# Exchange of the weight-residual and activation-residual subtractions between VectorE and GpSimd in the value phase of the PEER layers

A Trainium2 kernel in raw Bass, reviewed for correctness before it was run.

## The reference

~~~python
import math
import jax, jax.numpy as jnp
from jax import lax
import numpy as np
D_MODEL = 1024
BATCH = 1
SEQ = 512
DEPTH = 2
DEC_BATCH = 8
DEC_SEQ = 1
PAST_LEN = 2048
PAGE_SIZE = 128
N_MIXERS = 2
N_GMLP = (DEPTH + 1) // 2
N_ATT = DEPTH // 2
CHUNK = 128
GMLP_WIDTH = 2 * D_MODEL
GMLP_GROUPS = 8
GMLP_GROUP_DIM = GMLP_WIDTH // GMLP_GROUPS
N_HEADS = 16
HEAD_DIM = D_MODEL // N_HEADS
N_KV_HEADS = 4
GROUP = N_HEADS // N_KV_HEADS
IDX_HEADS = 8
IDX_DIM = 64
TOPK_MAX = 256
Q_BLOCK = 128
ROPE_THETA = 10000.0
IDX_SCALE = (IDX_DIM ** -0.5) * (IDX_HEADS ** -0.5)
ATT_SIZES = (N_HEADS * HEAD_DIM, N_KV_HEADS * HEAD_DIM, N_KV_HEADS * HEAD_DIM,
             IDX_HEADS * IDX_DIM, IDX_DIM, IDX_HEADS)
ATT_PROJ = sum(ATT_SIZES)
PEER_HEADS = 8
N_KEYS = 128
N_EXPERTS = N_KEYS * N_KEYS
PEER_TOPK = 16
PEER_KEY_DIM = 256
PEER_HALF = PEER_KEY_DIM // 2
PEER_BLOCK = 128
EPS = 1e-6
kernel_name = "gmlp_dsa_peer_hybrid_step"
def _rms(x, g):
    xf = x.astype(jnp.float32)
    y = xf * lax.rsqrt(jnp.mean(xf * xf, axis=-1, keepdims=True) + EPS)
    return (y * g.astype(jnp.float32)).astype(x.dtype)
def _rope(x, pos):
    half = x.shape[-1] // 2
    inv = jnp.exp(-math.log(ROPE_THETA) * jnp.arange(half, dtype=jnp.float32) / half)
    ang = pos.astype(jnp.float32)[:, None] * inv[None, :]
    cos = jnp.cos(ang)[:, None, :]
    sin = jnp.sin(ang)[:, None, :]
    xf = x.astype(jnp.float32)
    x1, x2 = xf[..., :half], xf[..., half:]
    return jnp.concatenate([x1 * cos - x2 * sin, x2 * cos + x1 * sin], axis=-1).astype(x.dtype)
def _gmlp_mix(h, w_in, v_g, w_s, b_s, w_out):
    B, T, _ = h.shape
    uv = h @ w_in
    u, v = uv[..., :GMLP_WIDTH], uv[..., GMLP_WIDTH:]
    v = _rms(v, v_g)
    n_chunks = -(-T // CHUNK)
    pad = n_chunks * CHUNK - T
    vp = jnp.pad(v, ((0, 0), (0, pad), (0, 0))).reshape(B, n_chunks, CHUNK, GMLP_GROUPS, GMLP_GROUP_DIM)
    causal = jnp.tril(jnp.ones((CHUNK, CHUNK), dtype=bool))
    ws = jnp.where(causal, w_s, 0)
    mixed = jnp.einsum('gts,bcsgd->bctgd', ws, vp) + b_s.T[None, None, :, :, None]
    mixed = mixed.reshape(B, n_chunks * CHUNK, GMLP_WIDTH)[:, :T]
    return (u * mixed) @ w_out, v
def _att_project(h, w_in, qn_g, kn_g, ikn_g, pos):
    B, T, _ = h.shape
    p = h @ w_in
    splits = [int(s) for s in np.cumsum(ATT_SIZES)[:-1]]
    q, k, v, qi, ki, wi = jnp.split(p, splits, axis=-1)
    q = _rope(_rms(q.reshape(B, T, N_HEADS, HEAD_DIM), qn_g), pos)
    k = _rope(_rms(k.reshape(B, T, N_KV_HEADS, HEAD_DIM), kn_g), pos)
    v = v.reshape(B, T, N_KV_HEADS, HEAD_DIM)
    qi = _rope(qi.reshape(B, T, IDX_HEADS, IDX_DIM), pos)
    ki = _rope(_rms(ki, ikn_g)[:, :, None, :], pos)[:, :, 0]
    return q, k, v, qi, ki, wi
def _sparse_attend(q, qi, wi, ki_all, q_pos, n_keep, gather_kv):
    B, Tq = q.shape[0], q.shape[1]
    s = jax.nn.relu(jnp.einsum('bthd,bsd->bths', qi, ki_all))
    score = jnp.einsum('bths,bth->bts', s, wi).astype(jnp.float32) * IDX_SCALE
    key_pos = jnp.arange(ki_all.shape[1])
    admissible = key_pos[None, :] <= q_pos[:, None]
    score = jnp.where(admissible[None], score, -jnp.inf)
    _, idx = lax.top_k(score, n_keep)
    sel_ok = idx <= q_pos[None, :, None]
    k_sel, v_sel = gather_kv(idx)
    qg = q.reshape(B, Tq, N_KV_HEADS, GROUP, HEAD_DIM)
    logits = jnp.einsum('bthgd,btnhd->bthgn', qg, k_sel).astype(jnp.float32) * (HEAD_DIM ** -0.5)
    logits = jnp.where(sel_ok[:, :, None, None, :], logits, -jnp.inf)
    prob = jax.nn.softmax(logits, axis=-1).astype(v_sel.dtype)
    o = jnp.einsum('bthgn,btnhd->bthgd', prob, v_sel)
    return o.reshape(B, Tq, N_HEADS * HEAD_DIM)
def _take_rows(a, idx):
    return jax.vmap(lambda ab, ib: ab[ib])(a, idx)
def _att_prompt(h, w_in, qn_g, kn_g, ikn_g, w_out):
    B, S, _ = h.shape
    pos = jnp.arange(S)
    q, k, v, qi, ki, wi = _att_project(h, w_in, qn_g, kn_g, ikn_g, pos)
    n_keep = min(TOPK_MAX, S // 4)
    nb = S // Q_BLOCK
    def gather(idx):
        return _take_rows(k, idx), _take_rows(v, idx)
    def blocks(a):
        return a.reshape((B, nb, Q_BLOCK) + a.shape[2:]).swapaxes(0, 1)
    def one_block(args):
        qb, qib, wib, posb = args
        return _sparse_attend(qb, qib, wib, ki, posb, n_keep, gather)
    o = lax.map(one_block, (blocks(q), blocks(qi), blocks(wi), pos.reshape(nb, Q_BLOCK)))
    o = o.swapaxes(0, 1).reshape(B, S, N_HEADS * HEAD_DIM)
    return o @ w_out, k, v, ki
def _att_sample(h, ck, cv, cik, page_table, w_in, qn_g, kn_g, ikn_g, w_out):
    B, T, _ = h.shape
    pos = PAST_LEN + jnp.arange(T)
    q, k, v, qi, ki, wi = _att_project(h, w_in, qn_g, kn_g, ikn_g, pos)
    n_pages = PAST_LEN // PAGE_SIZE
    ki_past = cik[page_table].reshape(B, n_pages * PAGE_SIZE, IDX_DIM)
    ki_all = jnp.concatenate([ki_past, ki], axis=1)
    n_keep = min(TOPK_MAX, (PAST_LEN + T) // 4)
    def gather(idx):
        is_new = (idx >= PAST_LEN)[..., None, None]
        past = jnp.minimum(idx, PAST_LEN - 1)
        phys = jnp.take_along_axis(page_table, (past // PAGE_SIZE).reshape(B, -1), axis=1).reshape(idx.shape)
        off = past % PAGE_SIZE
        new = jnp.clip(idx - PAST_LEN, 0, T - 1)
        k_sel = jnp.where(is_new, _take_rows(k, new), ck[phys, off])
        v_sel = jnp.where(is_new, _take_rows(v, new), cv[phys, off])
        return k_sel, v_sel
    o = _sparse_attend(q, qi, wi, ki_all, pos, n_keep, gather)
    return o @ w_out, k, v, ki
def _peer(h, w_q, sub_k1, sub_k2, expert_u, expert_v):
    shape = h.shape
    x = h.reshape(-1, D_MODEL)
    n = x.shape[0]
    nb = -(-n // PEER_BLOCK)
    xp = jnp.pad(x, ((0, nb * PEER_BLOCK - n), (0, 0))).reshape(nb, PEER_BLOCK, D_MODEL)
    def one_block(xb):
        q = (xb @ w_q).reshape(PEER_BLOCK, PEER_HEADS, 2, PEER_HALF)
        s1 = jnp.einsum('thd,kd->thk', q[:, :, 0], sub_k1).astype(jnp.float32)
        s2 = jnp.einsum('thd,kd->thk', q[:, :, 1], sub_k2).astype(jnp.float32)
        v1, i1 = lax.top_k(s1, PEER_TOPK)
        v2, i2 = lax.top_k(s2, PEER_TOPK)
        cand = (v1[..., :, None] + v2[..., None, :]).reshape(PEER_BLOCK, PEER_HEADS, PEER_TOPK * PEER_TOPK)
        cand_idx = (i1[..., :, None] * N_KEYS + i2[..., None, :]).reshape(PEER_BLOCK, PEER_HEADS, PEER_TOPK * PEER_TOPK)
        top_s, top_pos = lax.top_k(cand, PEER_TOPK)
        eidx = jnp.take_along_axis(cand_idx, top_pos, axis=-1)
        gate = jax.nn.softmax(top_s, axis=-1)
        u = expert_u[eidx]
        act = jax.nn.gelu(jnp.einsum('thkd,td->thk', u, xb))
        vv = expert_v[eidx]
        return jnp.einsum('thk,thkd->td', (gate * act).astype(vv.dtype), vv)
    y = lax.map(one_block, xp).reshape(-1, D_MODEL)[:n]
    return y.reshape(shape)
def setup_inputs(seed: int = 0) -> dict:
    key = jax.random.key(seed)
    ks = jax.random.split(key, 24)
    n_pages = PAST_LEN // PAGE_SIZE
    n_used = DEC_BATCH * n_pages
    n_pool = (5 * n_used + 3) // 4
    f32 = jnp.float32
    def nrm(k, shape, scale):
        return jax.random.normal(k, shape, f32) * scale
    def gain(k, shape):
        return 1.0 + 0.02 * jax.random.normal(k, shape, f32)
    page_table = jax.random.permutation(ks[0], n_pool)[:n_used].reshape(DEC_BATCH, n_pages).astype(jnp.int32)
    return {
        "x_prompt": nrm(ks[1], (BATCH, SEQ, D_MODEL), 1.0),
        "x_sample": nrm(ks[2], (DEC_BATCH, DEC_SEQ, D_MODEL), 1.0),
        "cache_k": nrm(ks[3], (N_ATT, n_pool, PAGE_SIZE, N_KV_HEADS, HEAD_DIM), 1.0),
        "cache_v": nrm(ks[4], (N_ATT, n_pool, PAGE_SIZE, N_KV_HEADS, HEAD_DIM), 1.0),
        "cache_idx_k": nrm(ks[5], (N_ATT, n_pool, PAGE_SIZE, IDX_DIM), 1.0),
        "page_table": page_table,
        "norm_mix_g": gain(ks[6], (DEPTH, D_MODEL)),
        "norm_ffn_g": gain(ks[7], (DEPTH, D_MODEL)),
        "gmlp_w_in": nrm(ks[8], (N_GMLP, D_MODEL, 2 * GMLP_WIDTH), D_MODEL ** -0.5),
        "gmlp_v_g": gain(ks[9], (N_GMLP, GMLP_WIDTH)),
        "gmlp_w_s": nrm(ks[10], (N_GMLP, GMLP_GROUPS, CHUNK, CHUNK), CHUNK ** -0.5),
        "gmlp_b_s": gain(ks[11], (N_GMLP, GMLP_GROUPS, CHUNK)),
        "gmlp_w_out": nrm(ks[12], (N_GMLP, GMLP_WIDTH, D_MODEL), 0.5 * GMLP_WIDTH ** -0.5),
        "att_w_in": nrm(ks[13], (N_ATT, D_MODEL, ATT_PROJ), D_MODEL ** -0.5),
        "att_q_norm_g": gain(ks[14], (N_ATT, HEAD_DIM)),
        "att_k_norm_g": gain(ks[15], (N_ATT, HEAD_DIM)),
        "att_idx_k_norm_g": gain(ks[16], (N_ATT, IDX_DIM)),
        "att_w_out": nrm(ks[17], (N_ATT, N_HEADS * HEAD_DIM, D_MODEL), (N_HEADS * HEAD_DIM) ** -0.5),
        "peer_w_q": nrm(ks[18], (DEPTH, D_MODEL, PEER_HEADS * PEER_KEY_DIM), D_MODEL ** -0.5),
        "peer_sub_k1": nrm(ks[19], (DEPTH, N_KEYS, PEER_HALF), PEER_HALF ** -0.5),
        "peer_sub_k2": nrm(ks[20], (DEPTH, N_KEYS, PEER_HALF), PEER_HALF ** -0.5),
        "peer_u": nrm(ks[21], (DEPTH, N_EXPERTS, D_MODEL), D_MODEL ** -0.5),
        "peer_v": nrm(ks[22], (DEPTH, N_EXPERTS, D_MODEL), 0.1),
    }
def reference(x_prompt, x_sample, cache_k, cache_v, cache_idx_k, page_table,
              norm_mix_g, norm_ffn_g,
              gmlp_w_in, gmlp_v_g, gmlp_w_s, gmlp_b_s, gmlp_w_out,
              att_w_in, att_q_norm_g, att_k_norm_g, att_idx_k_norm_g, att_w_out,
              peer_w_q, peer_sub_k1, peer_sub_k2, peer_u, peer_v):
    xp, xs = x_prompt, x_sample
    kp_l, vp_l, ip_l, ks_l, vs_l, is_l, cv_l = [], [], [], [], [], [], []
    for layer in range(DEPTH):
        a = layer // N_MIXERS
        hp = _rms(xp, norm_mix_g[layer])
        hs = _rms(xs, norm_mix_g[layer])
        if layer % N_MIXERS == 0:
            op, _ = _gmlp_mix(hp, gmlp_w_in[a], gmlp_v_g[a], gmlp_w_s[a], gmlp_b_s[a], gmlp_w_out[a])
            os_, v_rows = _gmlp_mix(hs, gmlp_w_in[a], gmlp_v_g[a], gmlp_w_s[a], gmlp_b_s[a], gmlp_w_out[a])
            cv_l.append(v_rows)
        else:
            op, kp, vp, ip = _att_prompt(hp, att_w_in[a], att_q_norm_g[a], att_k_norm_g[a],
                                         att_idx_k_norm_g[a], att_w_out[a])
            os_, ksm, vsm, ism = _att_sample(hs, cache_k[a], cache_v[a], cache_idx_k[a], page_table,
                                             att_w_in[a], att_q_norm_g[a], att_k_norm_g[a],
                                             att_idx_k_norm_g[a], att_w_out[a])
            kp_l.append(kp); vp_l.append(vp); ip_l.append(ip)
            ks_l.append(ksm); vs_l.append(vsm); is_l.append(ism)
        xp = xp + op
        xs = xs + os_
        xp = xp + _peer(_rms(xp, norm_ffn_g[layer]), peer_w_q[layer], peer_sub_k1[layer],
                        peer_sub_k2[layer], peer_u[layer], peer_v[layer])
        xs = xs + _peer(_rms(xs, norm_ffn_g[layer]), peer_w_q[layer], peer_sub_k1[layer],
                        peer_sub_k2[layer], peer_u[layer], peer_v[layer])
    new_k_prompt = jnp.stack(kp_l)
    new_v_prompt = jnp.stack(vp_l)
    new_idx_k_prompt = jnp.stack(ip_l)
    new_k_sample = jnp.stack(ks_l)
    new_v_sample = jnp.stack(vs_l)
    new_idx_k_sample = jnp.stack(is_l)
    new_chunk_v_sample = jnp.stack(cv_l)
    return (xp, xs, new_k_prompt, new_v_prompt, new_idx_k_prompt,
            new_k_sample, new_v_sample, new_idx_k_sample, new_chunk_v_sample)
_drawn_inputs = setup_inputs
def setup_inputs(seed=0):
    import zlib
    import numpy as np
    out = dict(_drawn_inputs(seed))
    spreads = {}
    factors = {'norm_ffn_g': 4.304,
     'gmlp_v_g': 2.776,
     'gmlp_b_s': 3.549,
     'att_q_norm_g': 8.0,
     'att_k_norm_g': 2.892}
    for name, (base, spread) in spreads.items():
        noise = np.random.default_rng([zlib.crc32(name.encode()), seed]).standard_normal(out[name].shape)
        drawn = base * np.exp(spread * noise) if base else spread * noise
        out[name] = __import__('jax').numpy.asarray(drawn.astype(out[name].dtype))
    for name, factor in factors.items():
        out[name] = (out[name] * factor).astype(out[name].dtype)
    return out
~~~

## The kernel before

This version passed the check below.

Parts that the change does not touch are left out, as marked.

~~~python
import math
from contextlib import ExitStack
import numpy as np
import concourse.bass as bass
from concourse import mybir
F32 = mybir.dt.float32
F32R = mybir.dt.float32r
BF16 = mybir.dt.bfloat16
U32 = mybir.dt.uint32
I32 = mybir.dt.int32
ALU = mybir.AluOpType
ACT = mybir.ActivationFunctionType
AX = mybir.AxisListType.X
P = 128
D = 1024
KC = D // P
TP, TS = 512, 8
T = TP + TS
HT = T // 2
NB = 5
BLOCK = [(b * P, P) for b in range(4)] + [(TP, TS)]
EPS = 1e-6
WIDTH = 2 * D
VT = WIDTH // P
GROUPS = 8
NHEAD, NKV, HD, IH = 16, 4, 64, 8
PH, NK, TOPK = 8, 128, 16
HTN = 2 * PH
SLOTS = PH * TOPK
TG = 16
ND = 448
NSG = (TP - ND) // TG
NG = ND // TG
NDB = TP // P
SR = PH * TS
RB = 4
GRP = 8
LOW = -3.0e38
PHASES = [("v_in", VT), ("u_in", VT), ("w_out", VT), ("q0", HTN), ("s0", NK), ("y0", NK),
          ("att", 20), ("ao", 8), ("q1", HTN), ("s1", NK), ("y1", NK)]
BASE = {}
N_SLABS = 0
# ... lines 43 to 45 left out
LEN = dict(PHASES)
DVE_TILES = {}
# ... lines 48 to 51 left out
MIX_AFTER = [[]] * 4 + [[0], [1], [2], [3], [4], [5], [6, 7], [8], [9, 10], [11, 12], [13], [14, 15]]
ACT_TILES = {"s0": 0, "s1": NK}
# ... lines 54 to 59 left out
OUTS = {"yT": (P, KC, T), "chunk_v": (TS, WIDTH), "kT": (HD, NKV, T), "vT": (P, 2, T), "kiT": (HD, T)}
TILES = [("ki", 0), ("wi", 0)] + [("qi", j) for j in range(4)] + [("k", j) for j in range(NKV)] + [
    ("q", j) for j in range(8)] + [("v", j) for j in range(2)]
NORMED = {"ki": 2, "k": 1, "q": 0}
ROPED = {"ki", "k", "q", "qi"}
PAST, PAGES, NPOOL = 2048, 16, 160
SK = PAST + 1
UNIT = 4
NU = PAGES // UNIT
UK = UNIT * P
IDX_SCALE = (HD ** -0.5) * (IH ** -0.5)
KEEP_P, KEEP_S = 128, 256
LANES = P // TS
ITEMS = 4 * NHEAD
DIGITS = 32 // 4 + 3
STEPS = NU * TS
OUT = -1.0e30
def build(nc, a, outs, layers=2):
    LAST_L = layers - 1
    stop_slab = N_SLABS if layers == 2 else BASE["att"]
    es = ExitStack()
    with es:
        def sem(name):
            return es.enter_context(nc.semaphore(name))
        START = 16512
# ... lines 85 to 180 left out
        HG = TG // 2
# ... lines 182 to 287 left out
        acc = es.enter_context(nc.psum_tensor("acc", [P, 2, 2, 512], F32))
        misc = es.enter_context(nc.psum_tensor("misc", [P, 4, 512], F32))
        act_d = [nc.dram_tensor(f"act_d{l}", [NK, P, ND], F32).ap() for l in range(2)]
        gate_d = [nc.dram_tensor(f"gate_d{l}", [NG, P, NK, TG], F32).ap() for l in range(2)]
        route_d = [nc.dram_tensor(f"route_d{l}", [NSG, TG, 3, PH, TOPK], F32).ap() for l in range(2)]
# ... lines 293 to 353 left out
        TAIL = 2 * TOPK - 8
        Y_FIRST = 2 * TOPK - TAIL
        STEPS_OF = [min(P, ND - b * P) // HG for b in range(NDB)]
        N_CONST = 10
        N_ATT = 13
        @block.sync
        def _(sp):
            def load(n, r):
                sp.dma_start(raw[r][:], a["slabs"][n].rearrange("p (c m) -> p c m", c=KC)).then_inc(
                    raw_loaded[r], 16)
            sp.dma_start(x[:], a["xT"]).then_inc(x_loaded, 16)
            for r in range(4):
                load(r, r)
            def next_load(q, r):
                sp.wait_ge(hi_done, q * 4 + (r - 3))
                sp.wait_ge(lo_done, q * 4 + (r - 3))
                load(q * 4 + r, r)
            def loads(first, last):
# ... lines 372 to 374 left out
            def peer_loads(l, last):
# ... lines 376 to 378 left out
                def step(q, r):
                    next_load(q + (q0 + 1), r)
                    n = q * 4 + r
                    sp.wait_ge(acc_free_act, n + (l * NK + 3))
                    sp.dma_start(act_d[l][n], gelu[:, r % 2, :]).then_inc(act_stored[r % 2], 16)
                def steps(count):
# ... lines 385 to 436 left out
        def _(pe):
            def slab(n, r, par, m_hi, m_lo, start=True, stop=True, free=None, made=None):
                pe.wait_ge(hi_done, n + 1)
                pe.wait_ge(lo_done, n + 1)
                if free is not None:
                    pe.wait_ge(*free)
                for c in range(KC):
                    if made is not None:
                        made(c)
                    for w, m in ((w_hi[r], m_hi), (w_hi[r], m_lo), (w_lo[r], m_hi)):
                        for half in range(2):
                            last = pe.matmul(acc[:, par, half, 0:HT], w[:, c, :],
                                             m(c)[:, half * HT:(half + 1) * HT],
                                             start=start and c == 0 and w is w_hi[r] and m is m_hi,
                                             stop=stop and c == KC - 1 and w is w_lo[r])
                last.then_inc(slab_done, 1)
            def dense(n, r, par, m_hi, m_lo, free, made=None):
                pe.wait_ge(hi_done, n + 1)
                pe.wait_ge(lo_done, n + 1)
                pe.wait_ge(*free)
                for c in range(KC):
                    for w, m in ((w_hi[r], m_hi), (w_hi[r], m_lo), (w_lo[r], m_hi)):
                        last = pe.matmul(acc[:, 0, par, 0:ND], w[:, c, :], m(c)[:, 0:ND],
                                         start=c == 0 and w is w_hi[r] and m is m_hi,
                                         stop=c == KC - 1 and w is w_lo[r])
                last.then_inc(slab_done, 1)
            def norm(k):
                for c in range(KC):
# ... lines 465 to 516 left out
            def out_steps(m, first=False):
                for par in range(2):
                    for kh in range(2):
                        slab(m * 2 + (BASE["w_out"] + 2 * par + kh), kh, par,
                             lambda c: g_hi[:, kh * KC + c, :], lambda c: g_lo[:, kh * KC + c, :],
                             start=kh == 0, stop=kh == 1,
                             free=(acc_free_dve, m + (DVE_TILES["w_out"] + par + 1)) if kh == 0 else None,
                             made=(lambda c: pe.wait_ge(g_lo_done, kh * KC + c + 1)) if first and par == 0 else None)
            out_steps(0, True)
            with pe.Fori(2, 8, 2) as m:
# ... lines 527 to 536 left out
            def peer(l):
# ... lines 538 to 566 left out
                for b, (t0, w) in enumerate(BLOCK[:NDB]):
                    B = l * NDB + b
# ... lines 569 to 619 left out
                def y_group(j, par):
                    for c in range(GRP):
                        m_hi = lambda k: y_hi[par][:, k, :]
                        m_lo = lambda k: y_lo[par][:, k, :]
                        if c == 0:
                            pe.wait_ge(y_lo_done, j * GRP + (W0 + GRP))
                        dense(j * GRP + (base + c), c % 2, c % 2, m_hi, m_lo,
                              free=(acc_free_dve, j * GRP + (DVE_TILES[f"y{l}"] + c + 1)))
# ... lines 628 to 806 left out
            norm(1)
            linear("q0", 1)
            peer(0)
            if layers == 2:
# ... lines 811 to 817 left out
        def _(act):
# ... lines 819 to 822 left out
            def split(q, r, first=False):
                act.wait_ge(raw_loaded[r], q * 16 + 16)
                if not first:
                    act.wait_ge(slab_done, q * 4 + (r - 1))
                act.activation(w_hi[r % 2][:], raw[r][:], ACT.Copy).then_inc(hi_done, 1)
            def ahead(q, r, last=False):
                if not last:
                    split(q + 1 if r == 3 else q, (r + 1) % 4)
# ... lines 831 to 857 left out
            def v_steps(q, first):
                for r in range(4):
                    ahead(q, r)
                    if not (first and r == 0):
                        m = q * 4 + (r - 1)
                        par = (r + 1) % 2
# ... lines 864 to 887 left out
            for f in range(VT):
                n = BASE["u_in"] + f
                ahead(n // 4, n % 4)
            for f in range(VT):
                if f == 0:
                    act.wait_ge(vnorm_done, NB)
                    act.dma_start(outs["chunk_v"], vtok[0:TS, 4, :]).then_inc(vout, 16)
                    act.wait_ge(slab_done, BASE["w_out"])
                act.wait_ge(g_done, f + 1)
                act.activation(g_hi[:, f, :], u[:, f, :], ACT.Copy).then_inc(g_hi_done, 1)
            def plain(phase, last=False):
                q0 = BASE[phase] // 4
                with act.Fori(q0, q0 + LEN[phase] // 4, 1) as q:
                    for r in range(4):
                        ahead(q, r)
            plain("w_out")
            norm(1, lambda c: (acc_free_dve, DVE_TILES["w_out"] + c + 3))
            plain("q0")
            def peer(l):
                q0 = BASE[f"s{l}"] // 4
                B0 = BASE[f"s{l}"]
                done = [0]
                H0 = l * 2 * NG
                def s_step(q, r):
                    ahead(q + q0, r)
                    n = q * 4 + r
                    par = r % 2
                    act.wait_ge(slab_done, n + (B0 + 1))
                    act.wait_ge(act_stored[par], (q * 2 + (l * NK // 2 + r // 2 + 1)) * 16)
                    act.activation(gelu[:, par, :], acc[:, 0, par, 0:ND], ACT.Gelu_apprx_tanh).then_inc(acc_free_act, 1)
                def s_only(count):
                    with act.Fori(done[0] // 4, (done[0] + count) // 4, 1) as q:
# ... lines 920 to 929 left out
                J = NK // GRP
                W0 = l * NK
                def load_group(j, par):
                    act.dma_start(abuf[par][:], act_d[l][bass.ds(j * GRP, GRP)].rearrange("i p t -> p i t")).then_inc(
                        group_loaded[par], 16)
                    act.dma_start(gbuf[par][:], gate_d[l][:, :, bass.ds(j * GRP, GRP), :].rearrange(
                        "n p i t -> p n i t")).then_inc(group_loaded[par], 16)
                def load_first():
                    for par in range(2):
                        act.wait_ge(act_stored[par], (l * NK // 2 + 2 * GRP // 2 + 1) * 16)
                        act.wait_ge(gate_stored[par], ((l + 1) * NG // 2 + 1) * 16)
                    load_group(0, 0)
                    load_group(1, 1)
                def hi_part(j, c, par):
                    act.wait_ge(y_mult, j * GRP + (W0 + c + 1))
                    act.activation(y_hi[par][:, c, 0:ND], abuf[par][:, c, :], ACT.Copy).then_inc(y_hi_done, 1)
                act.wait_ge(s_sc_done, l + 1)
                act.activation(scS[0:SR], acc[0:SR, 0, 1, 0:2 * P].rearrange("p (s i) -> p s i", s=2),
                               ACT.Copy).then_inc(s_sc_taken, 1)
                for b, (t0, w) in enumerate(BLOCK[:NDB]):
                    B = l * NDB + b
# ... lines 951 to 968 left out
                    act.wait_ge(routeT_done, B + 1)
                    wd = min(w, ND - t0)
                    act.activation(idxT[:, :, t0:t0 + wd],
                                   misc[:, 2, 0:2 * P].rearrange("p (k t) -> p k t", k=2)[:, :, 0:wd],
# ... lines 973 to 998 left out
                group_act(0)
                s_only(NK - 4 - done[0])
                q = done[0] // 4
                for r in range(4):
# ... lines 1003 to 1006 left out
                for j in range(J):
                    par = j % 2
                    if j + 2 < J:
                        act.wait_ge(y_lo_done, W0 + (j + 1) * GRP)
                        load_group(j + 2, par)
                    for c in range(GRP):
                        n = j * GRP + c
                        ahead(yq0 + n // 4, n % 4, last=l == LAST_L and n == NK - 1)
                        if j + 1 < J:
                            if c == 0:
                                act.wait_ge(slab_done, j * GRP + BASE[f"y{l}"])
                            hi_part(j + 1, c, 1 - par)
                        if n % 32 == Y_FIRST % 32 + TOPK and n // 32 < NSG - 1:
                            group_act(n // 32 + 1)
                        if n % 32 == Y_FIRST % 32 + 1 and n // 32 < NSG:
                            group_out(n // 32)
            def attention():
                base = BASE["att"]
                q0 = base // 4
                n_norm = [0]
                def after(s):
# ... lines 1028 to 1042 left out
                for s in range(20):
                    ahead(q0 + s // 4, s % 4)
                    if TILES[s][0] in NORMED:
                        act.wait_ge(traw_done, sum(k in ROPED for k, _ in TILES[:s]) + 1)
# ... lines 1047 to 1057 left out
                def take_products(u, n):
# ... lines 1059 to 1066 left out
                    act.activation(logits[:, u * UK:u * UK + n], misc[:, 2 + (u % 2), 0:n], ACT.Copy).then_inc(
                        s_log_taken, 1)
                act.wait_ge(slab_done, base + 20)
                act.dma_start(behind[:], a["behind"].partition_broadcast(P)).then_inc(behind_loaded, 16)
                for k in range(STEPS):
# ... lines 1072 to 1078 left out
                    if k % TS == TS - 1:
                        act.wait_ge(unit_used, 4 + k + 1)
                        take_products(k // TS, UK)
                    if k % 2 == 0 and 2 <= k and k + 3 < STEPS:
                        load_unit(k + 3)
                act.wait_ge(s_new_done, 1)
# ... lines 1085 to 1117 left out
                for i in range(ITEMS + 4):
                    if i >= NHEAD + 3 and (i - 3) % NHEAD == 0:
                        b = (i - 3) // NHEAD - 1
                        for k in range(2):
# ... lines 1122 to 1155 left out
        def _(dve):
# ... lines 1157 to 1161 left out
            def norm(k):
# ... lines 1163 to 1168 left out
                for c in range(0, KC, 2):
# ... lines 1170 to 1173 left out
                    dve.tensor_tensor(h_lo[:, c, :], sq[:, c, :], h_hi[:, c, :].bitcast(F32),
                                      ALU.subtract).then_inc(h_lo_even, 1)
            def halves(t):
                return t.rearrange("p (h t) -> p h t", h=2)
# ... lines 1178 to 1184 left out
            def v_steps(n, first):
                for r in range(4):
                    dve.wait_ge(slab_done, n + r + 1)
                    if not first or r >= 2:
                        dve.wait_ge(vtr_done, n + r - 1)
                    dve.tensor_copy(halves(vT[:, r % 2, :]), acc[:, r % 2, :, 0:HT]).then_inc(acc_free_dve, 1)
# ... lines 1191 to 1216 left out
            for f in range(VT):
                n = BASE["u_in"] + f
                dve.wait_ge(slab_done, n + 1)
                dve.tensor_copy(halves(u[:, f, :]), acc[:, n % 2, :, 0:HT]).then_inc(acc_free_dve, 1)
                dve.wait_ge(acc_free_dve, DVE_TILES["u_in"] + f + 3)
                for g in MIX_AFTER[f]:
                    mixed(g)
            for f in range(VT):
                dve.wait_ge(g_hi_done, f + 1)
                dve.tensor_tensor(g_lo[:, f, :], u[:, f, :], g_hi[:, f, :].bitcast(F32), ALU.subtract).then_inc(
                    g_lo_done, 1)
            for m in range(8):
                dve.wait_ge(slab_done, BASE["w_out"] + 2 * m + 2)
                dve.tensor_tensor(halves(x[:, m, :]), halves(x[:, m, :]), acc[:, m % 2, :, 0:HT], ALU.add).then_inc(
                    acc_free_dve, 1)
            norm(1)
            def q_tiles(l):
                with dve.Fori(0, HTN // 2, 1) as i:
                    for r in range(2):
                        dve.wait_ge(slab_done, i * 2 + (BASE[f"q{l}"] + r + 1))
                        dve.tensor_copy(halves(qT[:, bass.ds(i * 2 + r, 1), :].squeeze(1)),
                                        acc[:, r, :, 0:HT]).then_inc(acc_free_dve, 1)
# ... lines 1239 to 1252 left out
            def chosen(w, heads, values, scratch, kv, ki, kf, sums, sums2, tv, tp, td, rw, rwf, pick, out, exp_in):
# ... lines 1254 to 1263 left out
                dve.tensor_tensor(td[0:w], tv[0:w], tv[0:w, :, 0:1].to_broadcast([w, heads, TOPK]),
                                  ALU.subtract).then_inc(exp_in, 1)
                dve.tensor_scalar(rw[0:w, 0], tp[0:w], 4, None, ALU.logical_shift_right).then_inc(dve_step, step.up())
                dve.tensor_scalar(rw[0:w, 1], tp[0:w], 15, None, ALU.bitwise_and).then_inc(dve_step, step.up())
# ... lines 1268 to 1291 left out
            def routing(l, b):
                t0, w = BLOCK[b]
                B = l * NDB + b
# ... lines 1295 to 1301 left out
            def sample_routing(l):
                dve.wait_ge(s_sc_taken, l + 1)
                chosen(SR, 1, scS, workS, keyvS, keyiS, keyfS, candS, cworkS, topvS, toppS, topdS, rowS, rowfS, hotS,
                       routeS, s_gate_in)
                dve.scalar_tensor_tensor(expert[0:SR], routeS[0:SR, 0, 0], float(NK), routeS[0:SR, 1, 0], ALU.mult,
                                         ALU.add).then_inc(expert_done, 1)
            def sample_dot(l, k):
# ... lines 1309 to 1357 left out
            def group_add(l, g):
                dve.wait_ge(p_y_done, l * NSG + g + 1)
                t0 = ND + g * TG
                dve.tensor_tensor(x[:, :, t0:t0 + TG], x[:, :, t0:t0 + TG],
                                  misc[:, 2, 0:KC * TG].rearrange("p (c t) -> p c t", c=KC), ALU.add).then_inc(
# ... lines 1363 to 1372 left out
            def peer(l):
# ... lines 1374 to 1386 left out
                for b, (t0, w) in enumerate(BLOCK[:NDB]):
                    B = l * NDB + b
# ... lines 1389 to 1400 left out
                        dve.wait_ge(h_rows_taken, l + 1)
                        dve.tensor_copy(count_row, iota[:]).then_inc(dve_step, step.up())
                        dve.wait_ge(dve_step, step.at)
                    dve.wait_ge(slotT_done, B + 1)
                    if b == 3:
                        dve.wait_ge(s_y_done, l + 1)
                        dve.tensor_tensor(x[:, :, TP:T], x[:, :, TP:T],
                                          acc[:, 1, 0, 0:KC * TS].rearrange("p (c t) -> p c t", c=KC),
                                          ALU.add).then_inc(s_y_added, 1)
                        dve.tensor_tensor(h_sp[:], h_hi[:, :, ND:TP].bitcast(F32), h_lo[:, :, ND:TP].bitcast(F32),
                                          ALU.add).then_inc(dve_step, step.up())
                        dve.wait_ge(dve_step, step.at)
                        group_rows(l, 0)
                    for r in range(STEPS_OF[b]):
                        half = H0 + t0 // HG + r
                        one_hots(half, t0 + r * HG, r % 2, half < 2)
                        if b == 1:
                            sample_dot(l, r)
                        if b == 2:
                            sample_value(l, r)
                        if b == 3 and r == 3:
                            dve.wait_ge(p_route_loaded, 16 * NSG * PH * (l + 1))
                            dve.scalar_tensor_tensor(expertP[:], routeP[:, :, 0], float(NK), routeP[:, :, 1], ALU.mult,
                                                     ALU.add).then_inc(p_expert_done, 1)
                    if b == 1:
                        dve.wait_ge(rows_used, l * 2 * TOPK + TOPK)
                        dve.sem_inc(dots_done, 1)
                    if b == 2:
                        dve.wait_ge(rows_used, (l + 1) * 2 * TOPK)
                        dve.sem_inc(v_sum_done, 1)
                W0 = l * NK
                J = NK // GRP
                GL0 = l * (J // 2)
                def weigh(j, c):
                    par = j % 2
                    if c == 0:
                        dve.wait_ge(group_loaded[par], 32 * (GL0 + j // 2 + 1))
                    dve.tensor_tensor(abuf[par][:, c, :].rearrange("p (n t) -> p n t", t=TG),
                                      abuf[par][:, c, :].rearrange("p (n t) -> p n t", t=TG),
                                      gbuf[par][:, :, c, :], ALU.mult).then_inc(y_mult, 1)
                def low_part(j, c):
                    par = j % 2
                    dve.wait_ge(y_hi_done, W0 + j * GRP + c + 1)
                    dve.tensor_tensor(y_lo[par][:, c, 0:ND], abuf[par][:, c, :], y_hi[par][:, c, 0:ND].bitcast(F32),
                                      ALU.subtract).then_inc(y_lo_done, 1)
                def sparse(i):
                    g, k = divmod(i, 2 * TOPK)
                    if k < TOPK:
                        group_dot(l, g, k)
                    else:
                        group_value(l, g, k - TOPK)
                    if k == TOPK and g + 1 < NSG:
                        group_rows(l, g + 1)
                for i in range(TOPK):
                    sparse(i)
                for c in range(GRP):
                    weigh(0, c)
                for c in range(GRP):
                    sparse(TOPK + c)
                    low_part(0, c)
                for n in range(NK):
                    j, c = divmod(n, GRP)
                    if j + 1 < J:
                        if c == 0:
                            weigh(j + 1, 0)
                        if c + 1 < GRP:
                            weigh(j + 1, c + 1)
                    if TAIL + n < NSG * 2 * TOPK:
                        sparse(TAIL + n)
                    if j + 1 < J:
                        low_part(j + 1, c)
                    if n % 32 == 18 and n // 32 < NSG:
                        group_add(l, n // 32)
                    dve.wait_ge(slab_done, BASE[f"y{l}"] + n + 1)
                    dve.wait_ge(acc_free_dve, DVE_TILES[f"y{l}"] + n + 2 - GRP + 1)
                    dve.tensor_tensor(x[:, c, 0:ND], x[:, c, 0:ND], acc[:, 0, c % 2, 0:ND],
                                      ALU.add).then_inc(acc_free_dve, 1)
            def attention():
                base = BASE["att"]
                n_norm, n_rot = [0], [0]
                dve.wait_ge(att_loaded, 16 * N_ATT)
                dve.wait_ge(h_lo_even, 3 * KC // 2)
                dve.wait_ge(h_lo_odd, 3 * KC // 2)
                dve.memset(qiM[:], 0.0).then_inc(dve_step, step.up())
                dve.memset(qM[:], 0.0).then_inc(dve_step, step.up())
                dve.wait_ge(dve_step, step.at)
                dve.sem_inc(sel_ready, 1)
                def after(s):
                    kind, j = TILES[s]
                    par = s % 2
                    if kind not in ROPED:
                        return
                    if kind in NORMED:
                        dve.wait_ge(hs_done, n_norm[0] + 1)
                        dve.tensor_scalar(halves(ms_h[:]), misc[:, 0:2, 0:HT], 1.0 / HD, EPS, ALU.mult,
                                          ALU.add).then_inc(hs_taken, 1)
                    n = n_rot[0]
                    dve.wait_ge(rot_done, n + 1)
                    dve.tensor_tensor(halves(rb[:]), acc[:, par, :, 0:HT], halves(sinT[:]), ALU.mult).then_inc(
                        acc_free_dve, 1)
                    dve.wait_ge(acc_free_dve, DVE_TILES["att"] + s + 3)
                    dve.wait_ge(ra_done, n + 1)
                    if kind in NORMED:
                        dve.tensor_tensor(ra[n % 2][:], ra[n % 2][:], rb[:], ALU.add).then_inc(ra_used, 1)
                        dve.wait_ge(rms_h_done, n_norm[0] + 1)
                        r = rms_h[n_norm[0] % 2]
                        dve.reciprocal(r[:], r[:]).then_inc(rrms_done, 1)
                        n_norm[0] += 1
                    else:
                        dve.tensor_tensor(dest[kind](j), ra[n % 2][:], rb[:], ALU.add).then_inc(ra_used, 1)
                        dve.wait_ge(ra_used, n + 1)
                        dve.sem_inc(rope_done, 1)
                    dve.wait_ge(ra_used, n + 1)
                    n_rot[0] += 1
                for s in range(20):
                    kind, j = TILES[s]
                    par = s % 2
                    dve.wait_ge(slab_done, base + s + 1)
                    src = acc[:, par, :, 0:HT]
                    if kind in NORMED:
# ... lines 1521 to 1660 left out
                def output(i):
                    b, h = divmod(i, NHEAD)
                    dve.wait_ge(exp_done, i + 1)
                    if b and h == 0:
                        dve.wait_ge(oT_done, 2 * b)
                    dve.reciprocal(rinv[:, i:i + 1], psums[:, i:i + 1]).then_inc(dve_step, step.up())
# ... lines 1667 to 1670 left out
                for i in range(ITEMS + 4):
                    if i >= NHEAD + 3 and (i - 3) % NHEAD == 0:
                        b = (i - 3) // NHEAD - 1
                        for k in range(2):
                            dve.wait_ge(oT_hi, 2 * b + k + 1)
                            part = h_hi[:, 4 * k:4 * k + 4, b * P:(b + 1) * P]
                            dve.tensor_tensor(h_lo[:, 4 * k:4 * k + 4, b * P:(b + 1) * P],
                                              acc[:, 1, k, :].rearrange("p (k t) -> p k t", t=P), part.bitcast(F32),
                                              ALU.subtract).then_inc(oT_lo, 1)
                    if i < ITEMS:
                        biased(i)
                    if 3 <= i < ITEMS + 3:
                        output(i - 3)
                dve.wait_ge(oS_done, 1)
                dve.tensor_tensor(h_lo[:, :, TP:T], oS[:], h_hi[:, :, TP:T].bitcast(F32), ALU.subtract).then_inc(
                    oS_done, 1)
                for m in range(8):
                    dve.wait_ge(slab_done, BASE["ao"] + m + 1)
                    dve.tensor_tensor(halves(x[:, m, :]), halves(x[:, m, :]), acc[:, m % 2, :, 0:HT], ALU.add).then_inc(
                        acc_free_dve, 1)
# ... lines 1691 to 1700 left out
        def _(pool):
            def split(q, r, first=False):
                pool.wait_ge(hi_done, q * 4 + (r + 1))
                if not first:
                    pool.wait_ge(slab_done, q * 4 + (r - 1))
                pool.tensor_tensor(w_lo[r % 2][:], raw[r][:], w_hi[r % 2][:].bitcast(F32), ALU.subtract).then_inc(
                    lo_done, 1)
            def ahead(q, r, last=False):
                if not last:
                    split(q + 1 if r == 3 else q, (r + 1) % 4)
            def plain(q0, count):
                with pool.Fori(q0, q0 + count, 1) as q:
                    for r in range(4):
                        ahead(q, r)
            def norm(k):
                for c in range(1, KC, 2):
                    pool.wait_ge(h_hi_done, k * KC + c + 1)
                    pool.tensor_tensor(h_lo[:, c, :], sq[:, c, :], h_hi[:, c, :].bitcast(F32),
                                       ALU.subtract).then_inc(h_lo_odd, 1)
            split(0, 0, first=True)
            norm(0)
            for r in range(4):
                ahead(0, r)
            plain(1, BASE["q0"] // 4 - 1)
            norm(1)
            plain(BASE["q0"] // 4, HTN // 4)
            def peer(l):
                q0 = BASE[f"s{l}"] // 4
                done = 0
                def fetch(of, l, k, j):
                    if j >= 2:
                        pool.wait_ge(rows_used, j - 1)
                    pool.indirect_dma_start(out=rows[k % 2][0:SR, :], out_offset=None, in_=a[f"{of}{l}"],
                                            in_offset=bass.IndirectOffsetOnAxis(ap=expert[0:SR, k:k + 1], axis=0)).then_inc(
                        rows_loaded[k % 2], 16)
                for b in range(NDB):
                    if b not in (1, 2):
                        plain(q0 + done // 4, 3 + STEPS_OF[b] // 4)
                        done += 12 + STEPS_OF[b]
                        continue
                    j0 = l * 2 * TOPK + (TOPK if b == 2 else 0)
                    of = "u" if b == 1 else "v"
                    plain(q0 + done // 4, 2)
                    if b == 1:
                        pool.wait_ge(expert_done, l + 1)
                    fetch(of, l, 0, j0)
                    fetch(of, l, 1, j0 + 1)
                    done += 8
                    plain(q0 + done // 4, 1)
                    done += 4
                    for r in range(P // HG):
                        ahead(q0 + (done + r) // 4, r % 4)
                        if r < TOPK - 2:
                            fetch(of, l, r + 2, j0 + r + 2)
                    done += P // HG
                def group_fetch(i):
                    g, k = divmod(i, 2 * TOPK)
                    n = l * NSG * 2 * TOPK + i
                    if n >= RB:
                        pool.wait_ge(p_rows_used, n - RB + 1)
                    of = "u" if k < TOPK else "v"
                    pool.indirect_dma_start(out=rows_p[n % RB][:], out_offset=None, in_=a[f"{of}{l}"],
                                            in_offset=bass.IndirectOffsetOnAxis(
                                                ap=expertP[:, g, k % TOPK:k % TOPK + 1], axis=0)).then_inc(
                        p_rows_loaded[n % RB], 16)
                fetched = 0
                for n in range(done, 2 * NK):
                    ahead(q0 + n // 4, n % 4, last=l == LAST_L and n == 2 * NK - 1)
                    if n == done:
                        pool.wait_ge(p_expert_done, l + 1)
                        for par in range(2):
                            pool.wait_ge(gate_stored[par], ((l + 1) * NG // 2 + 1) * 16)
                    while fetched < min(n - done + 3, NSG * 2 * TOPK):
                        group_fetch(fetched)
                        fetched += 1
            peer(0)
            if layers == 2:
                pool.wait_ge(acc_free_dve, DVE_TILES["att"] + 2)
                for dst, src in ((cosT, "cos"), (sinT, "sin"), (rot, "rot"), (headones, "headones"), (again, "again"),
                                 (cbias, "cbias"), (sel8, "sel8"), (e64, "e64"), (e8, "e8"), (lanes, "lanes"),
                                 (lane_step, "lane_step"), (lane_sum, "lane_sum"),
                                 (table, "table")):
                    pool.dma_start(dst[:], a[src]).then_inc(att_loaded, 16)
                norm(2)
                n_ra, n_rms = [0], [0]
                normed = {}
                def scale(s):
                    if s in normed:
                        n, m = normed[s]
                        kind, j = TILES[s]
                        pool.wait_ge(ra_used, n + 1)
                        pool.wait_ge(rrms_done, m + 1)
                        pool.tensor_tensor(dest[kind](j), ra[n % 2][:], rms_h[m % 2][:], ALU.mult).then_inc(rrms_used, 1)
                        pool.wait_ge(rrms_used, m + 1)
                        pool.sem_inc(rope_done, 1)
                for s in range(20):
                    ahead(BASE["att"] // 4 + s // 4, s % 4)
                    scale(s - 2)
                    kind, j = TILES[s]
                    if kind in ROPED:
                        n = n_ra[0]
                        pool.wait_ge(traw_done, n + 1)
                        if n >= 2:
                            pool.wait_ge(ra_used, n - 1)
                        pool.tensor_tensor(ra[n % 2][:], traw[s % 2][:], cosT[:], ALU.mult).then_inc(ra_done, 1)
                        if kind in NORMED:
                            normed[s] = n, n_rms[0]
                            n_rms[0] += 1
                        n_ra[0] += 1
                scale(18)
                scale(19)
                plain(BASE["ao"] // 4, 2)
                norm(3)
                plain(BASE["q1"] // 4, HTN // 4)
                peer(1)
                pool.wait_ge(kv_out, 48)
            pool.wait_ge(acc_free_dve, DVE_TILES[f"y{LAST_L}"] + NK + 2)
            pool.dma_start(outs["yT"], x[:]).then_inc(stored, 16)
            pool.wait_ge(stored, 16)
            pool.wait_ge(vout, 16)
def _slabs(w):
    n = w.shape[1] // P
# ... lines 1823 to 1829 left out
def rotary():
# ... lines 1831 to 1838 left out
    return np.tile(np.cos(ang), (4, 1)).astype(f), np.tile(np.sin(ang), (4, 1)).astype(f), swap
def layout(i, layers=2):
# ... lines 1841 to 1844 left out
    for l in range(layers):
        if l == 1:
            slabs += att_slabs(i)
        slabs.append(_slabs(np.asarray(i["peer_w_q"])[l]))
        slabs.append(np.asarray(i["peer_u"])[l].reshape(P, NK, KC, P).transpose(1, 3, 2, 0).reshape(NK, P, D))
        slabs.append(np.asarray(i["peer_v"])[l].reshape(P, NK // GRP, GRP, KC, P).transpose(1, 3, 0, 2, 4).reshape(
            NK, P, D))
    xs = np.concatenate([np.asarray(i["x_prompt"])[0], np.asarray(i["x_sample"])[:, 0]], 0)
    ws = np.asarray(i["gmlp_w_s"])[0]
# ... lines 1854 to 1856 left out
    arrays = {
# ... lines 1858 to 1870 left out
        "sel_t": np.tile(np.eye(TS, dtype=f), (PH, 1)),
        "sel_p": np.tile(np.eye(TG, dtype=f), (PH, 1)),
# ... lines 1873 to 1876 left out
    if layers == 2:
        cos, sin, swap = rotary()
        g = np.stack([np.tile(np.asarray(i[n])[0], 2) for n in ("att_q_norm_g", "att_k_norm_g", "att_idx_k_norm_g")], 1)
# ... lines 1880 to 1889 left out
        arrays |= {
# ... lines 1891 to 1894 left out
            "sel8": np.tile(np.eye(IH, dtype=f), (1, TS)),
# ... lines 1896 to 1905 left out
def kernel(**inputs):
# ... lines 1907 to 1910 left out
    a = {n: nc.dram_tensor(f"{n}_in", v.shape, mybir.dt.from_np(v.dtype), kind="ExternalInput").ap()
         for n, v in arrays.items()}
    outs = {n: nc.dram_tensor(f"{n}_out", s, F32, kind="ExternalOutput").ap() for n, s in OUTS.items()}
# ... lines 1914 to 1922 left out
~~~

## The change

In the y phase of each PEER layer, every weight slab needs a low part `w_lo = raw - w_hi`, and every activation tile needs `y_lo = abuf - y_hi`. GpSimd made the first and VectorE the second. The change gives the larger 1024-column weight subtraction to the faster VectorE for slabs `BASE[y]+1` to `BASE[y]+127`, and gives the 448-column activation subtraction of groups 1 to 15 to GpSimd. Semaphore counts stay as they were; extra waits on `lo_done` mark the two hand-overs.

~~~diff
--- before.py
+++ after.py
@@ -1442,8 +1442,15 @@
                     par = j % 2
                     dve.wait_ge(y_hi_done, W0 + j * GRP + c + 1)
                     dve.tensor_tensor(y_lo[par][:, c, 0:ND], abuf[par][:, c, :], y_hi[par][:, c, 0:ND].bitcast(F32),
                                       ALU.subtract).then_inc(y_lo_done, 1)
+                def weight_low(n):
+                    r = n % 4
+                    dve.wait_ge(hi_done, n + 1)
+                    dve.wait_ge(slab_done, n - 1)
+                    dve.wait_ge(lo_done, n)
+                    dve.tensor_tensor(w_lo[r % 2][:], raw[r][:], w_hi[r % 2][:].bitcast(F32), ALU.subtract).then_inc(
+                        lo_done, 1)
                 def sparse(i):
                     g, k = divmod(i, 2 * TOPK)
                     if k < TOPK:
                         group_dot(l, g, k)
@@ -1464,12 +1471,12 @@
                         if c == 0:
                             weigh(j + 1, 0)
                         if c + 1 < GRP:
                             weigh(j + 1, c + 1)
+                    if n < NK - 1:
+                        weight_low(BASE[f"y{l}"] + n + 1)
                     if TAIL + n < NSG * 2 * TOPK:
                         sparse(TAIL + n)
-                    if j + 1 < J:
-                        low_part(j + 1, c)
                     if n % 32 == 18 and n // 32 < NSG:
                         group_add(l, n // 32)
                     dve.wait_ge(slab_done, BASE[f"y{l}"] + n + 1)
                     dve.wait_ge(acc_free_dve, DVE_TILES[f"y{l}"] + n + 2 - GRP + 1)
@@ -1763,17 +1770,27 @@
                                             in_offset=bass.IndirectOffsetOnAxis(
                                                 ap=expertP[:, g, k % TOPK:k % TOPK + 1], axis=0)).then_inc(
                         p_rows_loaded[n % RB], 16)
                 fetched = 0
+                def low_part(j, c):
+                    par = j % 2
+                    pool.wait_ge(y_hi_done, l * NK + j * GRP + c + 1)
+                    pool.tensor_tensor(y_lo[par][:, c, 0:ND], abuf[par][:, c, :], y_hi[par][:, c, 0:ND].bitcast(F32),
+                                       ALU.subtract).then_inc(y_lo_done, 1)
                 for n in range(done, 2 * NK):
-                    ahead(q0 + n // 4, n % 4, last=l == LAST_L and n == 2 * NK - 1)
+                    if n < NK or n == 2 * NK - 1:
+                        if n >= NK and l < LAST_L:
+                            pool.wait_ge(lo_done, BASE[f"y{l}"] + NK)
+                        ahead(q0 + n // 4, n % 4, last=l == LAST_L and n == 2 * NK - 1)
                     if n == done:
                         pool.wait_ge(p_expert_done, l + 1)
                         for par in range(2):
                             pool.wait_ge(gate_stored[par], ((l + 1) * NG // 2 + 1) * 16)
                     while fetched < min(n - done + 3, NSG * 2 * TOPK):
                         group_fetch(fetched)
                         fetched += 1
+                    if NK <= n < 2 * NK - GRP:
+                        low_part((n - NK) // GRP + 1, n % GRP)
             peer(0)
             if layers == 2:
                 pool.wait_ge(acc_free_dve, DVE_TILES["att"] + 2)
                 for dst, src in ((cosT, "cos"), (sinT, "sin"), (rot, "rot"), (headones, "headones"), (again, "again"),
~~~

## The check

The check is the build for the chip, then a run in the instruction-level simulator with its race detector on. The run must end, and the outputs must be finite and agree with the reference within bounds. The ways it can end:

A. it passes
B. a data race: two accesses to the same memory (SBUF, PSUM or DRAM) that nothing orders, a PSUM bank conflict among them
C. a semaphore race: a wait that different increments can meet, or an increment or clear that is not ordered with a wait and can change what the wait sees
D. deadlock or hang: instructions wait on each other for ever, whether the build finds the cycle, the simulator stops, or the run times out
E. NaN or inf turns up in an output or on the way
F. wrong values: finite, but they differ from the reference by more than the check allows
G. a read of memory that was never written or still holds another tile's data, or an access out of bounds
H. the build refuses the kernel: no space, an operand or instruction that the hardware rules do not allow, or a check of the builder such as low-precision accumulation
I. the chip stops the program with an error

## The review, before the run

The base numbers are y0 = 192, att = 320, y1 = 492, with 620 slabs in all. All bases are multiples of 4, so `r = n % 4` picks the same `raw[r]` and `w_hi[r % 2]` as ScalarE's split.

**lo_done, counts and hand-over.** GpSimd still runs `ahead` for n < 128, and the last of these makes slab BASE_y, so the count reaches BASE_y+1. VectorE's first `weight_low(BASE_y+1)` waits `dve.wait_ge(lo_done, n)`, which is exactly that count. It runs for 127 slabs and ends at BASE_y+128. In layer 0, GpSimd then makes slab 320 after `pool.wait_ge(lo_done, BASE[f"y{l}"] + NK)` = 320. In the last layer `last` suppresses that split and the total is 620. Each increment has one possible maker, ordered with its neighbours.

**w_lo, w_hi, raw.**
- `dve.wait_ge(slab_done, n - 1)` frees `w_lo[r % 2]` from slab n-2.
- `hi_done` ≥ n+1 orders ScalarE's write of `w_hi`, and through its `raw_loaded` wait the DMA into `raw`.
- SP reloads `raw[r]` only after `lo_done` for the slab four earlier.
- ScalarE rewrites `w_hi` after `slab_done`, and TensorE's slab waited for `lo_done`, so VectorE's read is covered.

**y_lo_done, two makers.** VectorE gives counts 1 to 8 of each layer and GpSimd the remaining 120. GpSimd's first `low_part(1, 0)` waits on `y_hi_done`. ScalarE raises that after its own `act.wait_ge(y_lo_done, W0 + (j + 1) * GRP)` at j = 0, so the eight VectorE increments precede GpSimd's by an explicit chain. Layer 1's VectorE increments follow layer 0's through TensorE and `slab_done`. The range `NK <= n < 2 * NK - GRP` gives j = 1..15, c = 0..7, none missing and none twice.

**y_lo, y_hi, abuf.** GpSimd no longer follows VectorE's program order, nor waits on `slab_done` here. It does not need to: `hi_part(j + 1, ...)` is issued after `act.wait_ge(slab_done, j * GRP + BASE[f"y{l}"])`, so TensorE has finished group j-1 in the same `y_lo[par]`. That wait also covers the s-phase readers if `y_lo[1]` shares memory with the s-phase operands. VectorE's in-place `weigh` reaches GpSimd through `y_mult`, ScalarE and `y_hi_done`. The DMA refilling `abuf[par]` waits for `y_lo_done` of all of group j.

**Deadlock, the place that deserves the least trust.** GpSimd now blocks on `y_hi_done` between fetches.
- At y trip k, GpSimd fetches item 26+k, which needs `p_rows_used` through item 22+k, VectorE's trip k-2. Its `low_part` needs ScalarE's trip k, which needs `weigh` from VectorE's trip k-1, or the start of trip k when c = 0.
- VectorE's trip n consumes item 24+n, fetched at GpSimd trip n-2, after the `low_part` of trip n-3.
- `weight_low` needs ScalarE's `ahead` of trip n, which comes before that trip's `hi_part`.
- At trip 24, item 48 needs `group_act(1)`. ScalarE issues it after `hi_part`, whose `weigh` VectorE has already issued.
- ScalarE's wait on `y_lo_done` at j = 3 needs GpSimd trip 23 and items through 45, not item 48.

TensorE's slab m needs `weight_low` from trip m-1, before that trip's `sparse` and `group_add`. The existing `acc_free_dve` limit already tied slab m to the add of trip m-2, so hidden TensorE work between slabs gains no new cycle. At the boundary, items 24 and 25 are fetched at n = 126 and 127, before GpSimd's first `low_part`.

**Same-engine hazards.** VectorE's rewrite of `w_lo` two slabs later is covered by the `lo_done` and `slab_done` waits. `dve_step` and `acc_free_dve` counts are untouched.

**Operands.** Shapes, float32r outputs and bitcasts match the moved instructions; both engines already wrote such low parts. All GpSimd operands are in SBUF: DMA fills `abuf`, and `y_hi` and `y_lo` feed TensorE as moving operands. The PSUM page of the Trainium skill bars GpSimd from PSUM, and nothing here goes there.

**Numerics.** The same fp32 subtraction runs on a different engine.

What stays open is the omitted address map and the bodies of the sparse helpers. The `y_mult` chain carries VectorE's earlier history to GpSimd. Sparse scratch cannot overlap `y_lo[1]`, since both were already live together.

Chances: A 0.88, B 0.04, C 0.02, D 0.03, E 0.005, F 0.01, G 0.005, H 0.005, I 0.005.

Forecast: A

## The result

The version passed the check. It also gave the right result on a Trainium2 chip.

## An earlier try

An earlier version of this change failed with a semaphore race:

~~~text
SemaphoreRace: Pool (I-33564) increments semaphore 105:lo_done from 320 to 321 and is not ordered after SP (I-35217)'s wait for it >= 320, which can be met by DVE (I-27676) (incremented it to 320) and also by this update: on hardware the wait may pass after either.
~~~

From that version to this one:

~~~diff
--- before.py
+++ after.py
@@ -1772,18 +1772,20 @@
                         p_rows_loaded[n % RB], 16)
                 fetched = 0
                 def low_part(j, c):
                     par = j % 2
                     pool.wait_ge(y_hi_done, l * NK + j * GRP + c + 1)
                     pool.tensor_tensor(y_lo[par][:, c, 0:ND], abuf[par][:, c, :], y_hi[par][:, c, 0:ND].bitcast(F32),
                                        ALU.subtract).then_inc(y_lo_done, 1)
                 for n in range(done, 2 * NK):
                     if n < NK or n == 2 * NK - 1:
+                        if n >= NK and l < LAST_L:
+                            pool.wait_ge(lo_done, BASE[f"y{l}"] + NK)
                         ahead(q0 + n // 4, n % 4, last=l == LAST_L and n == 2 * NK - 1)
                     if n == done:
                         pool.wait_ge(p_expert_done, l + 1)
                         for par in range(2):
                             pool.wait_ge(gate_stored[par], ((l + 1) * NG // 2 + 1) * 16)
                     while fetched < min(n - done + 3, NSG * 2 * TOPK):
                         group_fetch(fetched)
                         fetched += 1
                     if NK <= n < 2 * NK - GRP:
~~~

## Which parts matter

Each of these was run through the same check:

- the change without its part at lines 1468 to 1471 (from `if TAIL + n < NSG * 2 * TOPK:`) of the kernel before: failed with a data race ("RaceCondition: Single-core race (core 0) / WRITE(h_lo_51) without proper synchronization with prior op WRITE(h_lo_51) which is DVE instruction #1744, but this WRITE is only synchronized with DVE instructions through #1741. / Prior Instruction I-26375 : DVE TensorTensor wait:S[y_hi_done]>=9 out=[dt.float32r@h_lo_51_set:[[4160, 128], [1, 448]]] in=[dt.float32@abuf1_149_set:[[3584, 128], [1, 448]], dt.float32@h_hi_50_set:[[4160, 128], [1, 448]]] op=AluOpType.subtract  update:S[y_lo_done]++1")

## Why

The change moves two subtractions between engines, so two semaphores, `lo_done` and `y_lo_done`, each get a second engine that increments them. The version holds because every change of maker is ordered by an explicit chain.

**lo_done, handed back to GpSimd at the end of layer 0.** This is the riskiest place, and the earlier try decides it. The phase lengths put y0 at slabs 192 to 319, so VectorE's last `weight_low` makes slab 319 and takes the count to 320. GpSimd then makes slab 320.

In the earlier try its split waited only for `hi_done` ≥ 321 and `slab_done` ≥ 319. Neither needs the low part of slab 319, because `slab_done` = 319 covers slabs through 318. GpSimd's increment could therefore arrive before VectorE's last one.

The tool named SP's wait for 320. It fits `sp.wait_ge(lo_done, q * 4 + (r - 3))` for slab 323, which reloads `raw[3]`, the buffer that slab 319 reads. Had GpSimd's increment met the wait, the DMA could have overwritten `raw[3]` under VectorE. By reading, TensorE's `pe.wait_ge(lo_done, n + 1)` for slab 319 was exposed in the same way; the tool reported only SP's.

The added line `pool.wait_ge(lo_done, BASE[f"y{l}"] + NK)` waits for 320. GpSimd's increment is still not ordered after SP's wait. It no longer matters, since the count cannot reach 320 without VectorE's increment. In the last layer there is no hand-back, because `last` suppresses the split.

**lo_done, handed to VectorE.** GpSimd's `ahead` for n = 127 makes slab 192 and the count becomes 193. `weight_low(193)` waits `dve.wait_ge(lo_done, n)`, which is 193. Without that line the same kind of race should open at the start of the phase (not run).

**y_lo and y_lo_done.** VectorE makes group 0 and GpSimd makes groups 1 to 15. The run without the part at lines 1468 to 1471 left VectorE's `low_part` in the loop. By those line numbers it also lacked the `weight_low` call, which the diff inserts there. It failed with a write race on `h_lo_51`, a tile that `weight_low` does not write, so the race speaks for the removal of `low_part`. The prior writer waits for `y_hi_done` ≥ 9, which in layer 0 is j = 1, c = 0. By the code the other writer is GpSimd's copy of the same tile; the printed message does not name its engine. Nothing orders the two copies.

In the final version ScalarE waits `act.wait_ge(y_lo_done, W0 + (j + 1) * GRP)` at j = 0 before it raises the `y_hi_done` that GpSimd needs. All eight VectorE increments therefore precede GpSimd's first.

**Reuse of y_lo and abuf.** The message shows that `y_lo[1]` is the memory of `h_lo`, the s-phase operand. `act.wait_ge(slab_done, j * GRP + BASE[f"y{l}"])` comes before `hi_part`, so TensorE has finished its s-phase reads, and later those of group j-1, before GpSimd writes. VectorE's read for `h_sp` takes columns from `ND` on, outside the 0:448 that GpSimd writes. VectorE's `weigh` reaches GpSimd through `y_mult`, ScalarE and `y_hi_done`.

**No cycle from the new wait.** In code order GpSimd reaches it at n = 255, after its last fetch and its last `low_part` (n = 247). VectorE makes slab 319 at its trip n = 126, and nothing that it waits for there needs slab 320.

**Not settled.** The forward hand-over and the range `NK <= n < 2 * NK - GRP` were not tested by removal. The bodies of the sparse helpers and the address map are left out. No timing is shown.

## On a chip

The result states that the chip also gave the right values, but a correct run does not show that the exchange is faster. The Trainium skill's SBUF page says a VectorE instruction with two SBUF inputs contends with a GpSimd instruction that reads SBUF, and `weight_low` and GpSimd's `low_part` are such a pair. The pair before the change, VectorE's `low_part` and GpSimd's weight subtraction, was of the same kind. What the contention costs in either version is not shown.

## The review in hindsight

The forecast was right. The deciding step was the count at the hand-over: "GpSimd then makes slab 320 after `pool.wait_ge(lo_done, BASE[f"y{l}"] + NK)` = 320". That line, with its condition, is exactly the difference between the earlier try and this version.

The treatment of `y_lo_done` also holds. The review found the ScalarE wait that puts VectorE's eight increments ahead of GpSimd's, and it checked the readers for the case that `y_lo[1]` shares memory with the s-phase operands. The tool message confirms that sharing.

One weakness is the depth of the argument. The review gave least trust to deadlock and did most of its trip-by-trip counting there, while the hand-back in layer 0 got one sentence. It did not ask what would happen without the line: the split's other waits (`hi_done` ≥ 321, `slab_done` ≥ 319) leave slab 319's low part open, and SP's wait for 320 could then pass early. Working that out would have shown why the line is needed, not only that the count matches.

## What to carry to other kernels

When work that increments a counting semaphore moves to another engine, and a wait on it could be met by either maker's increment, check each point where the maker changes, back as well as forth: see that the new maker's first increment is ordered after the old maker's last one, for example by a wait on the count or by a chain of other waits. Waits for the new maker's own inputs need not imply that, as the earlier try showed. Check also that the old maker's copy of the work is gone, because two copies that nothing orders race on the same tile.
